# A change to a kernel

A Trainium2 kernel in raw Bass. Each change is traced through the code before it is run; then its result is given, and at the end why.

## The inputs

From the reference program:

~~~python
D_MODEL = 1024
BATCH = 1
SEQ = 512
DEPTH = 2
D_MIX = D_MODEL
N_MIXERS = 4
GROUP_WIDTH = D_MIX // N_MIXERS
N_GROUP_HEADS = 4
HEAD_DIM = GROUP_WIDTH // N_GROUP_HEADS
N_IN_SLICES = 10
D_IN = N_IN_SLICES * GROUP_WIDTH
LRU_CONV = 4
LRU_C = 8.0
HGRN_CHUNK = 64
POOL_WINDOWS = (2, 4, 8, 16)
SCONV_WIDTH = 3
D_FF = 2816
N_EXPERTS = 8
TOP_K = 2
D_FF_EXPERT = 3584
ROW_BLOCK = 128
NORM_EPS = 1e-6
HEAD_NORM_EPS = 1e-5
N_DENSE = (DEPTH + 1) // 2
N_MOE = DEPTH // 2
kernel_name = 'hybrid_lru_hgrn2_pool_sconv_moe'
F32 = jnp.float32
_drawn_inputs = setup_inputs
def setup_inputs(seed: int = 0) -> dict:
    key = jax.random.key(seed)
    ks = jax.random.split(key, 32)
    def nrm(k, shape, fan_in):
        return jax.random.normal(k, shape, F32) * (fan_in ** -0.5)
    u = jax.random.uniform(ks[9], (DEPTH, GROUP_WIDTH), F32, minval=0.9, maxval=0.999)
    a0 = u ** (1.0 / LRU_C)
    lru_lambda = jnp.log(a0) - jnp.log1p(-a0)
    return {
        'x': jax.random.normal(ks[0], (BATCH, SEQ, D_MODEL), F32),
        'w_in': nrm(ks[1], (DEPTH, D_MODEL, D_IN), D_MODEL),
        'w_out': nrm(ks[2], (DEPTH, D_MIX, D_MODEL), D_MIX),
        'lru_conv_w': nrm(ks[3], (DEPTH, LRU_CONV, GROUP_WIDTH), LRU_CONV),
        'lru_conv_b': 0.01 * jax.random.normal(ks[4], (DEPTH, GROUP_WIDTH), F32),
        'lru_w_a': nrm(ks[5], (DEPTH, N_GROUP_HEADS, HEAD_DIM, HEAD_DIM), HEAD_DIM),
        'lru_b_a': 0.01 * jax.random.normal(ks[6], (DEPTH, GROUP_WIDTH), F32),
        'lru_w_x': nrm(ks[7], (DEPTH, N_GROUP_HEADS, HEAD_DIM, HEAD_DIM), HEAD_DIM),
        'lru_b_x': 0.01 * jax.random.normal(ks[8], (DEPTH, GROUP_WIDTH), F32),
        'lru_lambda': lru_lambda,
        'hgrn_lower_bounds': 0.1 * jax.random.normal(ks[10], (DEPTH, GROUP_WIDTH), F32),
        'hgrn_norm_g': 1.0 + 0.02 * jax.random.normal(ks[11], (DEPTH, HEAD_DIM), F32),
        'pool_w': nrm(ks[12], (DEPTH, len(POOL_WINDOWS), HEAD_DIM, HEAD_DIM), HEAD_DIM),
        'pool_scale': 1.0 + 0.1 * jax.random.normal(ks[13], (DEPTH, GROUP_WIDTH), F32),
        'sconv_w': nrm(ks[14], (DEPTH, SCONV_WIDTH, GROUP_WIDTH), SCONV_WIDTH),
        'norm_mix_g': 1.0 + 0.02 * jax.random.normal(ks[15], (DEPTH, D_MODEL), F32),
        'norm_ffn_g': 1.0 + 0.02 * jax.random.normal(ks[16], (DEPTH, D_MODEL), F32),
        'ffn_w_gate': nrm(ks[17], (N_DENSE, D_MODEL, D_FF), D_MODEL),
        'ffn_w_up': nrm(ks[18], (N_DENSE, D_MODEL, D_FF), D_MODEL),
        'ffn_w_down': nrm(ks[19], (N_DENSE, D_FF, D_MODEL), D_FF),
        'moe_w_router': nrm(ks[20], (N_MOE, D_MODEL, N_EXPERTS), D_MODEL),
        'moe_w1': nrm(ks[21], (N_MOE, N_EXPERTS, D_MODEL, D_FF_EXPERT), D_MODEL),
        'moe_w3': nrm(ks[22], (N_MOE, N_EXPERTS, D_MODEL, D_FF_EXPERT), D_MODEL),
        'moe_w2': nrm(ks[23], (N_MOE, N_EXPERTS, D_FF_EXPERT, D_MODEL), D_FF_EXPERT),
        'final_norm_g': 1.0 + 0.02 * jax.random.normal(ks[24], (D_MODEL,), F32),
    }
def setup_inputs(seed=0):
    import zlib
    import numpy as np
    out = dict(_drawn_inputs(seed))
    spreads = {}
    factors = {'lru_b_a': 46.381,
     'lru_b_x': 50.467,
     'hgrn_lower_bounds': 4.547,
     'hgrn_norm_g': 3.12,
     'final_norm_g': 8.139}
    for name, (base, spread) in spreads.items():
        noise = np.random.default_rng([zlib.crc32(name.encode()), seed]).standard_normal(out[name].shape)
        drawn = base * np.exp(spread * noise) if base else spread * noise
        out[name] = __import__('jax').numpy.asarray(drawn.astype(out[name].dtype))
    for name, factor in factors.items():
        out[name] = (out[name] * factor).astype(out[name].dtype)
    return out
~~~

## The kernel

This version passes the check below. Parts that the changes do not touch are left out, as marked.

~~~python
from contextlib import ExitStack
import numpy as np
import concourse.bass as bass
from concourse import mybir
F32 = mybir.dt.float32
F32R = mybir.dt.float32r
I32 = mybir.dt.int32
U32 = mybir.dt.uint32
U8 = mybir.dt.uint8
ALU = mybir.AluOpType
ACT = mybir.ActivationFunctionType
AX = mybir.AxisListType
P = 128
D = 1024
KT = D // P
T = 512
NT = T // P
# ... lines 18 to 23 left out
NE = 8
# ... lines 25 to 30 left out
N_IN = len(ORDER)
N_OUT = D // GW
# ... lines 33 to 35 left out
MOE0 = LAYER1 + N_IN + N_OUT
CW = 512
EC = FE // CW
NW = P + 24
IP = 6 * EC
AHEAD = 4
TAIL = NW - P
# ... lines 43 to 48 stand in the diff
COLS = {}
_at = 0
for _name, _n in (("conv_w", 8), ("conv_b", 2), ("b_a", 2), ("b_x", 2), ("lam", 2), ("hlb", 4),
                  ("pool_scale", 2), ("sconv_w", 6), ("ramp", 32), ("norm_g", 256),
                  ("bd_a", 256), ("bd_x", 256), ("bd_p", 256)):
    COLS[_name] = _at
    _at += _n
NPAR = _at
MC_ONES, MC_LOWER, MC_IOTA, MC_ZERO, MC_TOK, MC_N, MC_E, MC_LIMIT = 0, 128, 256, 264, 272, 276, 404, 412
MC_ROW = MC_LIMIT + NE * NT
# ... lines 59 to 62 left out
def build(nc, x, w_in, w_out, w_gate, w_up, w_down, w_router, w1, w3, w2, norm_rows, params, ident,
          masks, moe_const, no_token, token_row, out):
    ctx = ExitStack()
    with ctx:
# ... lines 67 to 78 left out
        def sem(name):
            return ctx.enter_context(nc.semaphore(name))
# ... lines 81 to 114 left out
        mult = sb("mult", full)
# ... lines 116 to 143 left out
        xg = [sb(f"xg{i}", [P, D]) for i in range(2)]
# ... lines 145 to 147 left out
        chosen = at("chosen", [P, 2, T], F32R, xg0)
# ... lines 149 to 160 left out
        token_at = mcon[:, 0:T]
        wr = sb("wr", [P, KT, NE])
        idx = sb("idx", [P, MAX_BLOCKS + 1], U32)
        col = sb("col", [P, 2], U32)
        colf = sb("colf", [P, 2])
        slots = sb("slots", [P, NT, 2], U32)
        tokens = sb("tokens", [P, NT], U32)
        items = sb("items", [1, 64], I32)
        rt = sb("rt", [P, 20, NT * NE])
        assert base[0] <= nc.sbuf_usable_end
        ps = ctx.enter_context(nc.psum_tensor("ps", [P, 8, 512], F32))
# ... lines 172 to 177 left out
        w_hi_done = sem("w_hi_done")
        w_hi_half = sem("w_hi_half")
        w_lo_done = sem("w_lo_done")
        w_used = sem("w_used")
# ... lines 182 to 273 left out
        up_ps = sem("up_ps")
# ... lines 275 to 284 left out
        y_ps = sem("y_ps")
        ya_ready = sem("ya_ready")
        y_added = sem("y_added")
        yt_tr = sem("yt_tr")
        item_out = sem("item_out")
        y_stored = sem("y_stored")
        yacc_free = sem("yacc_free")
        mult_zeroed = sem("mult_zeroed")
        y_zeroed = sem("y_zeroed")
# ... lines 294 to 303 stand in the diff
        spread_done = sem("spread_done")
        out_stored = [sem(f"out_stored{i}") for i in range(2)]
        read_done = {FG: e_ready, Q: qf_ready, V: v_ready, A_X: ax_read, O_G: og_ready, A_G: ag_ready,
                     "gate": gates_ready, SC: sc_ready, SX: sx_read, SB: sb_read, PL: pl_read}
        def f32(ap):
            return ap.bitcast(F32)
        def pcol(name, i):
# ... lines 311 to 313 left out
        def output_done(eng, layer, key):
# ... lines 315 to 319 left out
            else:
                eng.wait_ge(w_used, layer * LAYER1 + ORDER.index(s) + 1)
# ... lines 322 to 328 left out
        def raw6(p):
            return raw[:, (MOE0 + p) % 3, :] if p % 6 < 3 else raw2[:, p % 6 - 3, :]
        def raw3(slot, k=KT):
            return raw[:, slot, :].rearrange("p (k n) -> p k n", k=k)
        block = ctx.enter_context(nc.Block())
        @block.sync
        def _(sp):
            for i in range(NT):
                sp.dma_start(h[:, i, :], x[0, i * P:(i + 1) * P, :]).then_inc(x_loaded[i], 16)
                if i == 1:
                    sp.dma_start(grow, norm_rows[0].partition_broadcast(P)).then_inc(grow_first, 16)
            def load(n, src, k=KT):
                if n >= 3:
                    sp.wait_ge(w_lo_done, n - 2)
# ... lines 343 to 345 left out
            for layer in range(DEPTH):
# ... lines 347 to 356 left out
                if layer == 0:
                    with sp.Fori(0, DC) as c:
                        for j in range(3):
                            n = DENSE0 + j
                            sp.wait_ge(w_lo_done, c * 3 + (n - 2))
# ... lines 362 to 370 left out
            def expert(n, e, first=False):
                def load_piece(p, c_, which):
                    kind, half = which
                    at_, slot = n * IP + p, p_static[0] % 6
                    if first and p_static[0] < 3:
                        sp.wait_ge(w_lo_done, MOE0 + p_static[0] - 2)
                    elif first and p_static[0] == 3:
                        sp.wait_ge(logits_turned, 1)
                    else:
                        sp.wait_ge(w_lo_done, at_ + (MOE0 - 5))
# ... lines 381 to 404 left out
            n_items = sp.value_load(items[0:1, 32:33], min_val=2, max_val=MAX_ITEMS)
            with sp.Fori(1, n_items) as n:
                expert(n, sp.value_load(items[0:1, bass.ds(n, 1)], min_val=0, max_val=NE - 1))
            for j in range(AHEAD):
                sp.wait_ge(w_lo_done, n_items * IP + (MOE0 + j - 5))
                sp.sem_inc(piece_early[j], 16)
                sp.sem_inc(piece_late[j], 16)
# ... lines 412 to 417 left out
        def _(pool):
# ... lines 419 to 427 left out
            pool.dma_start(grow, norm_rows[1].partition_broadcast(P)).then_inc(grow_loaded, 16)
            pool.wait_ge(w_used, DENSE0)
# ... lines 430 to 437 left out
            pool.dma_start(grow, norm_rows[2].partition_broadcast(P)).then_inc(grow_loaded, 16)
            pool.wait_ge(ds_done, 2)
            pool.dma_start(grow, norm_rows[3].partition_broadcast(P)).then_inc(grow_loaded, 16)
            pool.wait_ge(w_used, MOE0)
# ... lines 442 to 456 left out
            pool.dma_start(idx[:, :], by_block, allow_slow_non_contiguous=True).then_inc(idx_loaded, 16)
# ... lines 458 to 462 left out
            n_items = pool.value_load(items[0:1, 32:33], min_val=2, max_val=MAX_ITEMS)
            def gather(n, block, b):
                n_rows = (P, TAIL)[b]
                pool.tensor_copy(col[0:n_rows, b:b + 1], idx[0:n_rows, bass.ds(block + b, 1)]).then_inc(col_ready, 1)
                pool.wait_ge(col_ready, n * 2 + (b + 1))
                pool.nop(nofuse=True)
                pool.indirect_dma_start(xg[b][0:n_rows, :], None, hn_dram,
                                        bass.IndirectOffsetOnAxis(ap=col[0:n_rows, b:b + 1], axis=0)) \
                    .then_inc(xg_loaded[b], 16)
            with pool.Fori(0, n_items - 1) as n:
                pool.memset(yacc[:, :, :], 0.0).then_inc(yacc_free, 1)
                pool.memset(yturned[:, :, :], 0.0).then_inc(yacc_free, 1)
                block = pool.value_load(items[0:1, bass.ds(n + 17, 1)], min_val=0, max_val=MAX_BLOCKS - 1)
                for b in range(2):
                    pool.wait_ge(xt_tr, n * 2 + (b + 1))
                    gather(n, block, b)
                block = pool.value_load(items[0:1, bass.ds(n + 16, 1)], min_val=0, max_val=MAX_BLOCKS - 1)
                pool.wait_ge(item_out, n * 4 + 8)
                pool.nop(nofuse=True)
                pool.dma_start(y_dram[bass.ds(block * P, P), :], yacc[:, 0, :]).then_inc(y_stored, 16)
                pool.dma_start(y_dram[bass.ds(block * P + P, TAIL), :], yacc[0:TAIL, 1, :]).then_inc(y_stored, 16)
                pool.wait_ge(y_stored, n * 32 + 32)
                pool.nop(nofuse=True)
# ... lines 486 to 498 stand in the diff
                    if i:
                        pool.wait_ge(early_added, 2 * (i - 1) + j + 1)
                        pool.nop(nofuse=True)
# ... lines 502 to 522 stand in the diff
        def _(pe):
            def mm3(o_, lhi, llo, rhi, rlo, start, stop):
                pe.matmul(o_, lhi, rhi, start=start, stop=False)
                pe.matmul(o_, lhi, rlo, start=False, stop=False)
                return pe.matmul(o_, llo, rhi, start=False, stop=stop)
            def whi(n, k=KT):
                return w_his[:, n % 3, :].rearrange("p (k n) -> p k n", k=k)
            def wlo(n, k=KT):
                return w_los[:, n % 3, :].rearrange("p (k n) -> p k n", k=k)
            def spin(o_, n):
                for _ in range(n):
                    pe.transpose(o_, idt[:, :], idt[:, :])
            def norm_transposes(m):
                for i in range(NT):
                    if i >= 2 and m:
                        spin(ps[:, 0, i * P:(i + 1) * P], 4 * i - 5)
# ... lines 539 to 547 left out
            def project(layer, i):
                s, n = ORDER[i], layer * LAYER1 + i
                pe.wait_ge(*((w_lo_done, n + 1) if n else (first_lo, 1)))
                for u in range(2):
# ... lines 552 to 560 left out
                    else:
                        for k in range(KT):
                            if i == 0 and u == 0:
                                pe.wait_ge(in_lo, (2 * layer) * KT + k + 1)
                                if n == 0 and k == KT // 2:
                                    pe.wait_ge(w_lo_done, 1)
# ... lines 567 to 569 left out
                    last.then_inc((half_done, w_used)[u], 1)
# ... lines 571 to 601 left out
            def output(layer, j, tiles, ks, stop=False):
                n = layer * LAYER1 + N_IN + j
                for tt in tiles:
# ... lines 605 to 609 left out
                    if stop:
                        last.then_inc(w_used if tt == NT - 1 else out_done, 1)
            def o_of(hd, c):
                return ps[:, (7, 4)[hd % 2], c * P + (hd // 2) * HD:c * P + (hd // 2 + 1) * HD]
            def hgrn_tail(layer):
                first = layer * LAYER1 + N_IN
                pe.wait_ge(pl_read, 2 * (layer + 1))
                pe.wait_ge(w_lo_done, first + 1)
# ... lines 618 to 627 left out
                pe.wait_ge(w_lo_done, first + 2)
# ... lines 629 to 659 left out
                pe.wait_ge(w_lo_done, first + 3)
# ... lines 661 to 675 left out
                pe.wait_ge(w_lo_done, first + 4)
                output(layer, 3, range(NT), LRU_SCONV + POOLED + HGRN, stop=True)
            def dense_chunk(c):
                for j in range(2):
                    n = DENSE0 + j
                    pe.wait_ge(w_lo_done, c * 3 + (n + 1))
                    for ft in range(2):
# ... lines 683 to 688 left out
                        last.then_inc((gu_done, w_used)[ft], 1)
                n = DENSE0 + 2
                pe.wait_ge(w_lo_done, c * 3 + (n + 1))
                for pair in range(2):
                    for ft in range(2):
                        if pair == 0:
                            pe.wait_ge(hid_lo_ready, c * 2 + (ft + 1))
                        for t in range(2):
# ... lines 697 to 704 left out
                            if ft == 1:
                                last.then_inc(w_used if tt == NT - 1 else down_done, 1)
# ... lines 707 to 740 left out
            slot_hi = [w_his[:, (MOE0 + j) % 3, :] for j in range(3)] + [w_hi2[:, j, :] for j in range(3)]
            slot_lo = [w_los[:, (MOE0 + j) % 3, :] for j in range(3)] + [w_lo2[:, j, :] for j in range(3)]
            def up(b, kind, half, p, c_at, release):
                pe.wait_ge(w_lo_done, c_at + (MOE0 + p + 1))
# ... lines 745 to 750 left out
                if release:
                    last.then_inc(w_used, 1)
                elif half == 1:
                    last.then_inc((gate_ps, up_ps)[kind], 1)
# ... lines 755 to 761 left out
            def down(b, half, q, p, c_at, step, release):
# ... lines 763 to 769 left out
                for f in range(4):
                    if f % 2 == 0 and half == 0:
                        pe.wait_ge(w_lo_done, c_at + (MOE0 + p + f // 2 + 1))
# ... lines 773 to 776 left out
                if release:
                    last.then_inc(w_used, 2)
                else:
                    last.then_inc(y_ps, step)
# ... lines 781 to 792 left out
            def item_one(n):
# ... lines 794 to 815 left out
                pe.sem_inc(gate_ps, EC)
                pe.sem_inc(up_ps, EC)
                pe.sem_inc(yt_tr, 2)
            def pairs_of(t):
                return t.rearrange("p (a t) -> p a t", a=2)
            def turned_up(kind, f, p, c_at):
                bank = 4 * kind + f
                for k in range(KT):
                    hi_ = slot_hi[(p + k // 4) % 6].rearrange("p (k n) -> p k n", k=4)
                    lo_ = slot_lo[(p + k // 4) % 6].rearrange("p (k n) -> p k n", k=4)
                    if f == 0 and k % 4 == 0:
                        pe.wait_ge(w_lo_done, c_at + (MOE0 + p + k // 4 + 1))
# ... lines 828 to 831 left out
                if f == 1:
                    last.then_inc((gate_ps, up_ps)[kind], 1)
                elif f == 3:
                    last.then_inc(w_used, 2)
            def turned_down(d, p, c_at):
                bank = (4 + d) % 8
                for f in range(4):
                    if d == 0 and f % 2 == 0:
                        pe.wait_ge(w_lo_done, c_at + (MOE0 + p + f // 2 + 1))
# ... lines 841 to 846 left out
                if d == KT - 1:
                    last.then_inc(w_used, 2)
                elif d % 2:
                    last.then_inc(y_ps, 1)
            def item_turned(n):
# ... lines 852 to 889 left out
                pe.sem_inc(t_done, 2 * EC)
            spin(ps[:, 7, 0:P], 13)
# ... lines 892 to 898 left out
            spin(ps[:, 7, 0:P], 14)
            turned_next = pe.alloc_register("pe_turned_next")
            pe.wait_ge(items_ready, 1)
            n_items = pe.value_load(items[0:1, 32:33], min_val=2, max_val=MAX_ITEMS)
            pe.reg_load(turned_next, items[0:1, 48:49])
            with pe.Fori(0, n_items) as n:
                with pe.If(pe.snap(turned_next, min_val=0, max_val=1) > 0):
# ... lines 906 to 912 stand in the diff
                for half in range(2):
                    s_ = slice(half * 512, (half + 1) * 512)
                    if i == 0:
                        pe.wait_ge(last_lo_done, half + 1)
                    pe.matmul(ps[:, 2 * i + half, :], chosen[:, 0, to], last_hi[0][:, s_], start=True, stop=False)
                    pe.matmul(ps[:, 2 * i + half, :], chosen[:, 0, to], last_lo[0][:, s_], start=False, stop=False)
                for half in range(2):
# ... lines 920 to 922 left out
                    pe.matmul(ps[:, 2 * i + half, :], chosen[0:TAIL, 1, to], last_hi[1][0:TAIL, s_],
                              start=False, stop=False)
                    last = pe.matmul(ps[:, 2 * i + half, :], chosen[0:TAIL, 1, to], last_lo[1][0:TAIL, s_],
                                     start=False, stop=True)
                last.then_inc(spread_done, 1)
        @block.scalar
        def _(act):
            chain = [0]
            def link(ins):
                chain[0] += 1
                ins.then_inc(act_chain, 1)
                act.wait_ge(act_chain, chain[0])
            def round_piece(n):
                act.wait_ge(raw_loaded[n % 3], 16 * (n // 3 + 1))
                if n >= 3:
                    act.wait_ge(w_used, n - 2)
                act.activation(w_his[:, n % 3, :], raw[:, n % 3, :], ACT.Copy).then_inc(w_hi_done, 1)
# ... lines 940 to 955 left out
            def norm_evac(m):
                act.wait_ge(tr_done, 4 * (m + 1))
                for k in range(KT):
                    if m == 0 and k == KT // 2:
                        act.wait_ge(raw_loaded[0], 16)
                        act.activation(w_his[:, 0, PIECE // 2:PIECE], raw[:, 0, PIECE // 2:PIECE], ACT.Copy) \
                            .then_inc(w_hi_done, 1)
# ... lines 963 to 970 left out
            def mixers(layer):
# ... lines 972 to 1026 left out
                act.wait_ge(w_used, first + N_IN)
# ... lines 1028 to 1052 left out
            with act.Fori(0, DC) as c:
                def round_next(j):
                    n = DENSE0 + 3 + j
                    act.wait_ge(raw_loaded[n % 3], c * 16 + 16 * (n // 3 + 1))
                    act.wait_ge(w_used, c * 3 + (n - 2))
                    act.activation(w_his[:, n % 3, :], raw[:, n % 3, :], ACT.Copy).then_inc(w_hi_done, 1)
                round_next(-1)
                for ft in range(2):
                    if ft == 0:
                        act.wait_ge(gu_done, c * 2 + 1)
                    else:
                        act.wait_ge(w_used, c * 3 + (DENSE0 + 1))
# ... lines 1065 to 1073 left out
            slot_hi = [w_his[:, (MOE0 + j) % 3, :] for j in range(3)] + [w_hi2[:, j, :] for j in range(3)]
            def round_ahead(p, at_):
# ... lines 1076 to 1078 left out
                act.wait_ge(w_used, MOE0 if at_ is None else at_.pieces + (MOE0 + p - 5))
                act.activation(slot_hi[p % 6][:, 0:half], raw6(p)[:, 0:half], ACT.Copy).then_inc(w_hi_half, 1)
                act.wait_ge(piece_late[p % 6], landed)
                act.activation(slot_hi[p % 6][:, half:PIECE], raw6(p)[:, half:PIECE], ACT.Copy).then_inc(w_hi_done, 1)
            def silu_block(b, step):
                act.activation(gate_e, ps[:, 2 * b, :], ACT.Silu).then_inc(se_ready, step)
            def turned(b, q, step):
                act.wait_ge(t_done, q * 2 + (b + 1))
                act.activation(ht[:, :, 0, :], ps[:, 4, :].rearrange("p (f t) -> p f t", t=P), ACT.Copy) \
                    .then_inc(ht_hi_done, step)
            def turned_rows(b, n):
                act.wait_ge(xt_tr, n * 2 + (b + 1))
                if b == 0:
                    x_ = ps[:, 0:2, :].rearrange("p a (k t) -> p (a k) t", t=P)
                else:
                    x_ = ps[:, 2, 0:KT * TAIL].rearrange("p (k t) -> p k t", t=TAIL)
                act.activation(xt[:, :, 0, b * P:b * P + (P, TAIL)[b]], x_, ACT.Copy).then_inc(xt_hi_done, 1)
# ... lines 1096 to 1104 left out
            def gate_turned(q, pair):
                b = 2 * pair
                act.activation(gate_n[:, b:b + 2, :], ps[:, b:b + 2, 0:NW], ACT.Copy).then_inc(ga_ready, 1)
            def silu_turned(q, pair):
                act.wait_ge(gs_ready, q * 2 + (pair + 1))
                act.activation(gate_n[:, 2 * pair:2 * pair + 2, :], gate_n[:, 2 * pair:2 * pair + 2, :], ACT.Silu) \
                    .then_inc(se_ready, 1)
            def hidden_turned(q, at_, p):
                act.wait_ge(he_ready, q * 2 + 2)
                act.wait_ge(w_used, at_.pieces + (MOE0 + p))
                act.activation(ht_n[:, :, 0, :], hid_n, ACT.Copy).then_inc(ht_hi_done, 2)
# ... lines 1116 to 1118 left out
            act.activation(rt[:, 9, 4:8], rt[:, 9, 4:8], ACT.Exp).then_inc(par_act, 1)
# ... lines 1120 to 1125 left out
            n_items = act.value_load(items[0:1, 32:33], min_val=2, max_val=MAX_ITEMS)
            def item_one(n):
# ... lines 1128 to 1131 left out
                act.wait_ge(w_used, start_.pieces + (MOE0 + 2))
# ... lines 1133 to 1135 left out
                with act.Fori(0, EC - 1) as c:
# ... lines 1137 to 1140 left out
                    act.wait_ge(w_used, at_.pieces + (MOE0 + 6))
# ... lines 1142 to 1149 left out
            def item_turned(n):
# ... lines 1151 to 1156 left out
                act.wait_ge(w_used, start_.pieces + (MOE0 + 2))
# ... lines 1158 to 1163 left out
                with act.Fori(0, EC - 1) as c:
# ... lines 1165 to 1169 left out
                    act.wait_ge(w_used, at_.pieces + (MOE0 + 6))
# ... lines 1171 to 1180 left out
                act.wait_ge(yacc_free, n * 2 + 2)
# ... lines 1182 to 1186 left out
            with act.Fori(0, n_items) as n:
                turned_form = act.value_load(items[0:1, bass.ds(n + 48, 1)], min_val=0, max_val=1)
# ... lines 1189 to 1200 left out
        def _(dve):
            chain = [0]
            def link(ins):
                chain[0] += 1
                ins.then_inc(dve_chain, 1)
                dve.wait_ge(dve_chain, chain[0])
            def rest_piece(n):
                dve.wait_ge(w_hi_done, n + 1)
                dve.tensor_tensor(w_los[:, n % 3, :], raw[:, n % 3, :], f32(w_his[:, n % 3, :]), ALU.subtract) \
                    .then_inc(w_lo_done, 1)
# ... lines 1211 to 1239 left out
            def norm_evac(m):
                for k in range(KT):
                    if m == 0 and k == KT // 2:
                        dve.wait_ge(w_hi_done, 1)
                        dve.tensor_tensor(w_los[:, 0, PIECE // 2:PIECE], raw[:, 0, PIECE // 2:PIECE],
                                          f32(w_his[:, 0, PIECE // 2:PIECE]), ALU.subtract).then_inc(w_lo_done, 1)
# ... lines 1246 to 1251 left out
            def coefficients(layer):
# ... lines 1253 to 1261 left out
                dve.tensor_tensor(tmp[:, 4:6], lb1, tmp[:, 8:10], ALU.subtract).then_inc(par_dve, 1)
# ... lines 1263 to 1290 left out
            def level_exponents(layer, lv):
# ... lines 1292 to 1296 left out
                dve.tensor_tensor(e_right, right, mid, ALU.subtract).then_inc(ex_ready, 1)
# ... lines 1298 to 1319 left out
            def mixers(layer):
                first = layer * LAYER1
                if layer == 0:
                    norm(0)
                    dve.wait_ge(first_hi, 1)
                    dve.tensor_tensor(w_los[:, 0, 0:PIECE // 2], raw[:, 0, 0:PIECE // 2],
                                      f32(w_his[:, 0, 0:PIECE // 2]), ALU.subtract).then_inc(first_lo, 1)
# ... lines 1327 to 1349 left out
                for i in range(1, N_IN):
# ... lines 1351 to 1360 left out
                    if i == 8:
                        dve.wait_ge(xs_ready, LEVELS * (layer + 1))
                        last = decay[:, :, :].rearrange("p c (n t) -> p (c n) t", t=P)
                        dve.tensor_tensor(ex[1].rearrange("p c (n t) -> p (c n) t", t=P),
                                          last[:, :, P - 1:P].broadcast_to([P, CT * NT, P]), last,
                                          ALU.subtract).then_inc(gl_ready, 1)
# ... lines 1367 to 1420 left out
                    elif s == SB:
# ... lines 1422 to 1425 left out
                        dve.sem_inc(y_ready, 1)
                        dve.sem_inc(y_ready, 1)
# ... lines 1428 to 1501 left out
                for half in range(2):
                    s_ = slice(half * 512, (half + 1) * 512)
                    for tt in range(NT):
                        if tt < NT - 1:
                            dve.wait_ge(out_done, 3 * (4 * layer + 2 * half + 1) + tt + 1)
                        else:
                            dve.wait_ge(w_used, first + N_IN + 2 * half + 2)
# ... lines 1509 to 1525 left out
            dve.sem_inc(down_added, 4)
            def dense_chunk(c, last=False):
                def rest_next(j):
                    n = DENSE0 + 3 + j
                    dve.wait_ge(w_hi_done, c * 3 + (n + 1))
                    dve.tensor_tensor(w_los[:, n % 3, :], raw[:, n % 3, :], f32(w_his[:, n % 3, :]), ALU.subtract) \
                        .then_inc(w_lo_done, 1)
                rest_next(-1)
                for ft in range(2):
# ... lines 1535 to 1537 left out
                    else:
                        dve.wait_ge(w_used, c * 3 + (DENSE0 + 2))
# ... lines 1540 to 1545 left out
                for tt in range(NT):
# ... lines 1547 to 1553 left out
                    else:
                        dve.wait_ge(w_used, c * 3 + (DENSE0 + 3))
# ... lines 1556 to 1571 left out
            dve.tensor_tensor(wr_lo[:, :, :], wr[:, :, :], f32(wr_hi[:, :, :]), ALU.subtract).then_inc(wr_split, 1)
            norm_evac(3)
            dve.wait_ge(logits_turned, 1)
            dve.tensor_copy(fold[0:NE, :], ps[0:NE, 0, :]).then_inc(logits_copied, 1)
# ... lines 1576 to 1595 left out
            dve.tensor_tensor(rt[:, CH, :], rt[:, OH1, :], rt[:, OH2, :], ALU.add).then_inc(route_ready, 1)
            dve.tensor_tensor(rt[:, 9, 4:8], m2, m1, ALU.subtract).then_inc(route_ready, 1)
            slot_hi = [w_his[:, (MOE0 + j) % 3, :] for j in range(3)] + [w_hi2[:, j, :] for j in range(3)]
            slot_lo = [w_los[:, (MOE0 + j) % 3, :] for j in range(3)] + [w_lo2[:, j, :] for j in range(3)]
            def rest_ahead(p, at_):
                n, half = MOE0 + p, PIECE // 2
                dve.wait_ge(w_hi_half, p + 1 if at_ is None else at_ + (p + 1))
                dve.tensor_tensor(slot_lo[p % 6][:, 0:half], raw6(p)[:, 0:half], f32(slot_hi[p % 6][:, 0:half]),
                                  ALU.subtract)
                dve.wait_ge(w_hi_done, n + 1 if at_ is None else at_ + (n + 1))
                dve.tensor_tensor(slot_lo[p % 6][:, half:PIECE], raw6(p)[:, half:PIECE],
                                  f32(slot_hi[p % 6][:, half:PIECE]), ALU.subtract).then_inc(w_lo_done, 1)
            def picked_rows(j):
# ... lines 1609 to 1614 left out
                else:
                    dve.tensor_tensor(xt[:, 6:8, 1, :], ps[:, 2, 0:2 * NW].rearrange("p (k t) -> p k t", t=NW),
                                      f32(xt[:, 6:8, 0, :]), ALU.subtract).then_inc(xt_lo_done, 1)
# ... lines 1618 to 1642 left out
            def over_n(ap):
                return ap.unsqueeze(1).broadcast_to([1, 16, NE])
            n_row = mcon[0:1, MC_N:MC_N + 128].rearrange("p (n e) -> p n e", e=NE)
            e_row = mcon[0:1, MC_E:MC_E + NE]
            rest_of, turned_e, items_e, items_to = (rt[0:1, 17, 8 * i:8 * i + 8] for i in range(4))
            first_item, shift, last_item = (rt[0:1, 14, 8 * i:8 * i + 8] for i in range(3))
            flags = rt[0:1, 16, 8:24]
            link(dve.scalar_tensor_tensor(rest_of, blocks[0:1], -float(P), cnt[0:1], ALU.mult, ALU.add))
            link(dve.scalar_tensor_tensor(turned_e, rest_of, float(TAIL - P), over[0:1, :, 1], ALU.is_le, ALU.mult))
            link(dve.tensor_tensor(items_e, blocks[0:1], turned_e, ALU.subtract))
            link(dve.tensor_tensor_scan(items_to, items_e, zero_row[0:1], 0.0, ALU.add, ALU.add))
            link(dve.tensor_tensor(first_item, items_to, items_e, ALU.subtract))
            link(dve.tensor_tensor(shift, first_block[0:1], first_item, ALU.subtract))
            link(dve.tensor_scalar(last_item, items_to, -1.0, None, ALU.add))
            link(dve.tensor_tensor(w3v[0], n_row, over_n(first_item), ALU.is_ge))
            link(dve.tensor_tensor(w3v[1], n_row, over_n(items_to), ALU.is_ge))
            link(dve.tensor_tensor(w3v[0], w3v[0], w3v[1], ALU.subtract))
            link(dve.tensor_tensor(w3v[2], w3v[0], over_n(e_row), ALU.mult))
            link(dve.tensor_reduce(rt[0:1, 18, 0:16], w3v[2], AX.X, ALU.add))
            link(dve.tensor_tensor(w3v[1], w3v[0], over_n(shift), ALU.mult))
            link(dve.tensor_reduce(rt[0:1, 18, 16:32], w3v[1], AX.X, ALU.add))
            link(dve.tensor_tensor(rt[0:1, 18, 16:32], rt[0:1, 18, 16:32], n_row[:, :, 0], ALU.add))
            link(dve.tensor_tensor(w3v[3], n_row, over_n(last_item), ALU.is_equal))
            link(dve.tensor_tensor(w3v[3], w3v[3], over_n(turned_e), ALU.mult))
            link(dve.tensor_reduce(flags, w3v[3], AX.X, ALU.add))
# ... lines 1668 to 1673 stand in the diff
            picked_rows(1)
            rest_ahead(2, None)
            rest_ahead(3, None)
            dve.wait_ge(par_act, DEPTH + 1)
            g1, g2 = rt[:, 12, 0:4], rt[:, 12, 4:8]
            link(dve.tensor_scalar(rt[:, 12, 8:12], rt[:, 9, 4:8], 1.0, None, ALU.add))
            link(dve.reciprocal(g1, rt[:, 12, 8:12]))
            link(dve.tensor_tensor(g2, rt[:, 9, 4:8], g1, ALU.mult))
            starts, last_start, in_last = rt[:, 15, 8:16], rt[:, 15, 16:17], rt[:, 15, 20:24]
            g_last = rt[:, 12, 16:20]
            link(dve.scalar_tensor_tensor(starts, blocks, 0.0, first_block, ALU.is_gt, ALU.mult))
            link(dve.tensor_reduce(last_start, starts, AX.X, ALU.max))
            link(dve.tensor_scalar(last_start, last_start, float(P), None, ALU.mult))
# ... lines 1687 to 1693 stand in the diff
                    .then_inc(he_ready, step)
            def turned(b, q, step):
                dve.wait_ge(ht_hi_done, q * 2 + (b + 1))
                dve.tensor_tensor(ht[:, :, 1, :], ps[:, 4, :].rearrange("p (f t) -> p f t", t=P),
                                  f32(ht[:, :, 0, :]), ALU.subtract) \
                    .then_inc(ht_lo_done, step)
            def turned_rows(b, n):
                dve.wait_ge(xt_hi_done, n * 2 + (b + 1))
                if b == 0:
                    x_ = ps[:, 0:2, :].rearrange("p a (k t) -> p (a k) t", t=P)
                else:
                    x_ = ps[:, 2, 0:KT * TAIL].rearrange("p (k t) -> p k t", t=TAIL)
                t_ = slice(b * P, b * P + (P, TAIL)[b])
                dve.tensor_tensor(xt[:, :, 1, t_], x_, f32(xt[:, :, 0, t_]), ALU.subtract).then_inc(xt_lo_done, 1)
            def add(b, half, step):
                bank = ((5, 6), (7, 5))[b][half]
                s_ = slice(half * 512, (half + 1) * 512)
                dve.tensor_tensor(yacc[:, b, s_], yacc[:, b, s_], ps[:, bank, :], ALU.add).then_inc(y_added, step)
            def gate_turned(q, pair):
                dve.wait_ge(ga_ready, q * 2 + (pair + 1))
                b = 2 * pair
                dve.tensor_tensor(gate_n[:, b:b + 2, :], gate_n[:, b:b + 2, :], ps[:, b:b + 2, NW:2 * NW], ALU.add)                     .then_inc(gs_ready, 1)
            def hidden_turned(q, pair):
                b = 2 * pair
                dve.wait_ge(se_ready, q * 2 + (pair + 1))
                dve.tensor_tensor(hid_n[:, b:b + 2, :], gate_n[:, b:b + 2, :], ps[:, 4 + b:6 + b, 0:NW], ALU.mult)                     .then_inc(uv_ready, 1)
                dve.tensor_tensor(gate_n[:, b:b + 2, :], gate_n[:, b:b + 2, :], ps[:, 4 + b:6 + b, NW:2 * NW],
                                  ALU.mult).then_inc(us_ready, 1)
                dve.wait_ge(uv_ready, q * 2 + (pair + 1))
                dve.wait_ge(us_ready, q * 2 + (pair + 1))
                dve.tensor_tensor(hid_n[:, b:b + 2, :], hid_n[:, b:b + 2, :], gate_n[:, b:b + 2, :], ALU.add)                     .then_inc(he_ready, 1)
            def rest_turned(q):
                dve.wait_ge(ht_hi_done, q * 2 + 2)
                dve.tensor_tensor(ht_n[:, :, 1, :], hid_n, f32(ht_n[:, :, 0, :]), ALU.subtract) \
                    .then_inc(ht_lo_done, 2)
            def add_turned(q, pair):
                bank, d = (4 + 2 * pair) % 8, 2 * pair
                dve.tensor_tensor(yturned[:, d:d + 2, :], yturned[:, d:d + 2, :], ps[:, bank:bank + 2, 0:NW],
                                  ALU.add).then_inc(ya_ready, 1)
                dve.wait_ge(ya_ready, q * 4 + (pair + 1))
                dve.tensor_tensor(yturned[:, d:d + 2, :], yturned[:, d:d + 2, :], ps[:, bank:bank + 2, NW:2 * NW],
                                  ALU.add).then_inc(y_added, 1)
            dve.sem_inc(y_added, 4)
            dve.sem_inc(item_out, 4)
            n_items = dve.value_load(items[0:1, 32:33], min_val=2, max_val=MAX_ITEMS)
            def rows_complete(q):
                dve.wait_ge(y_added, q * 4 + 8)
                dve.sem_inc(item_out, 4)
                dve.sem_inc(gs_ready, 2 * EC)
                dve.sem_inc(us_ready, 2 * EC)
# ... lines 1744 to 1749 stand in the diff
                dve.wait_ge(w_used, n * IP + (MOE0 + 4))
                hidden(0, n * EC, 2)
                with dve.Fori(0, EC - 1) as c:
                    q, at_ = n * EC + c, n * IP + c * 6
                    rest_ahead(8, at_)
                    rest_ahead(9, at_)
                    turned(0, q, 2)
                    rest_ahead(10, at_)
                    rest_ahead(11, at_)
                    dve.wait_ge(w_used, at_ + (MOE0 + 8))
                    hidden(0, q + 1, 2)
                    rest_ahead(12, at_)
                    rest_ahead(13, at_)
                    dve.wait_ge(yacc_free, n * 2 + 2)
                    dve.wait_ge(y_ps, q * 3 + 3)
                    add(0, 0, 2)
                    dve.wait_ge(w_used, at_ + (MOE0 + 10))
                    add(0, 1, 2)
                q, at_ = n * EC + (EC - 1), n * IP + 6 * (EC - 1)
                turned(0, q, 2)
                for b in range(2):
                    turned_rows(b, n + 1)
                rest_ahead(8, at_)
                dve.wait_ge(y_ps, q * 3 + 3)
                add(0, 0, 2)
                rest_ahead(9, at_)
                dve.wait_ge(w_used, at_ + (MOE0 + 6))
                add(0, 1, 2)
                rows_complete(q)
            def item_turned(n):
# ... lines 1780 to 1784 left out
                dve.wait_ge(up_ps, n * EC + 1)
                hidden_turned(n * EC, 0)
                rest_ahead(7, n * IP)
                dve.wait_ge(w_used, n * IP + (MOE0 + 4))
                hidden_turned(n * EC, 1)
                rest_turned(n * EC)
                with dve.Fori(0, EC - 1) as c:
# ... lines 1792 to 1797 left out
                    dve.wait_ge(up_ps, q + 2)
                    hidden_turned(q + 1, 0)
                    rest_ahead(11, at_)
                    dve.wait_ge(w_used, at_ + (MOE0 + 8))
                    hidden_turned(q + 1, 1)
                    rest_ahead(12, at_)
                    dve.wait_ge(yacc_free, n * 2 + 2)
                    dve.wait_ge(y_ps, q * 3 + 1)
                    add_turned(q, 0)
                    for pair in (1, 2):
                        dve.wait_ge(y_ps, q * 3 + (pair + 1))
                        add_turned(q, pair)
                    dve.wait_ge(w_used, at_ + (MOE0 + 10))
                    add_turned(q, 3)
                    rest_turned(q + 1)
                    rest_ahead(13, at_)
                q, at_ = n * EC + (EC - 1), n * IP + 6 * (EC - 1)
                for b in range(2):
                    turned_rows(b, n + 1)
                rest_ahead(8, at_)
                for pair in range(3):
                    dve.wait_ge(y_ps, q * 3 + (pair + 1))
                    add_turned(q, pair)
# ... lines 1821 to 1832 stand in the diff
                s_ = slice(half * 512, (half + 1) * 512)
                dve.wait_ge(last_hi_done, half + 1)
                dve.tensor_tensor(last_lo[0][:, s_], yacc[:, 0, s_], f32(last_hi[0][:, s_]), ALU.subtract) \
                    .then_inc(last_lo_done, 1)
# ... lines 1837 to 1843 stand in the diff
                                         g_last[:, i:i + 1], h[:, i, :], ALU.mult, ALU.add).then_inc(h_ready, 1)
            spread(0)
            for i in range(NT):
                if i < NT - 1:
                    spread(i + 1)
                norm_var(4, i)
                norm_row(4, i)
_INS = ["x", "w_in", "w_out", "ffn_w_gate", "ffn_w_up", "ffn_w_down", "moe_w_router", "moe_w1",
        "moe_w3", "moe_w2", "norm_rows", "params", "ident", "masks", "moe_const", "no_token", "token_row"]
def lay_out(inputs):
    a = {k: np.ascontiguousarray(v) for k, v in inputs.items()}
# ... lines 1855 to 1900 left out
    a.update(norm_rows=norm_rows, params=np.stack(packed), ident=np.eye(P, dtype=np.float32), masks=masks,
             moe_const=mc, no_token=np.full(((MAX_BLOCKS + 1) * P, 1), T, np.uint32),
             token_row=np.arange(T, dtype=np.float32)[None, :])
# ... lines 1904 to 1917 left out
~~~

## The check

Each version is built for the chip and then run in the instruction-level simulator with its race detector on. The run must end, and the outputs must be finite and agree with the reference within bounds. A version can fail by a data race, a semaphore race, a deadlock, NaN or inf, wrong values, a read of memory that it has not written, or a refusal by the build. The simulator fills memory that was never written with NaN and refuses most reads of bytes that still belong to an earlier tile. The race detector takes semaphore waits and drains, with what follows from them, as order. Queue order serves between TensorE's matmuls and transposes, except in the row-tile case below; on another engine it does not order a compute instruction's write after an earlier compute instruction's read, whatever the distance. It also counts as data races, when nothing orders them, two engines on one PSUM bank and 32-partition quadrant, reads included; two matmuls from different row tiles of one tiling mode into one bank and quadrant; and two Pool instructions in which different Q7 cores both read or both write the same 16 partitions, the cores being counted from each operand's start partition. A wait on an engine's compute instruction covers its earlier compute instructions. Most reads of SBUF or PSUM bytes last written under another tensor's name are refused, padding included.

## Change 1, to the kernel above

~~~diff
--- before.py
+++ after.py
@@ -43,6 +43,7 @@
 MAX_BLOCKS = (2 * T + NE * (P - 1)) // P
 MAX_ITEMS = MAX_BLOCKS
 LEVELS = 8
+SPREAD_SPIN = 24
 LRU_SCONV, POOLED, HGRN = (6, 7, 0, 1), (4, 5), (2, 3)
 RING = [(s, u) for s in ORDER[:6] for u in range(2)] + [("gate", u) for u in range(4)] \
     + [(s, u) for s in ORDER[6:] for u in range(2)]
@@ -294,10 +295,10 @@
         comb_loaded = [sem(f"comb_loaded{i}") for i in range(8)]
         out_rows = sem("out_rows")
         token_rows = sem("token_rows")
+        columns_ready = sem("columns_ready")
         chosen_ready = sem("chosen_ready")
         gates_final = sem("gates_final")
         early_added = sem("early_added")
-        early_scaled = sem("early_scaled")
         tail_ready = sem("tail_ready")
         last_hi_done = sem("last_hi_done")
         last_lo_done = sem("last_lo_done")
@@ -486,13 +487,7 @@
             pool.memset(yacc[:, :, :], 0.0).then_inc(yacc_free, 1)
             pool.memset(yturned[:, :, :], 0.0).then_inc(yacc_free, 1)
             block = pool.value_load(items[0:1, bass.ds(n_items + 15, 1)], min_val=0, max_val=MAX_BLOCKS - 1)
-            pool.dma_start(token_at[:, :], token_row.partition_broadcast(P)).then_inc(token_rows, 16)
-            for b in range(2):
-                pool.tensor_copy(colf[:, b:b + 1], idx[:, bass.ds(block + b, 1)]).then_inc(chosen_ready, 1)
-            pool.wait_ge(chosen_ready, 2)
-            pool.wait_ge(token_rows, 16)
             pool.wait_ge(xt_tr, n_items * 2)
-            pool.wait_ge(gates_final, 1)
             pool.nop(nofuse=True)
             for i in range(NT):
                 for j in range(2):
@@ -502,21 +497,15 @@
                     pool.indirect_dma_start(xg[j][:, :], None, y_dram,
                                             bass.IndirectOffsetOnAxis(ap=slots[:, i, j:j + 1], axis=0)) \
                         .then_inc(comb_loaded[2 * i + j], 16)
-                for j in range(2):
-                    pool.wait_ge(comb_loaded[2 * i + j], 16)
-                    if j:
-                        pool.wait_ge(early_added, 2 * i + 1)
-                    pool.tensor_scalar(xg[j][:, :], xg[j][:, :], rt[:, 12, 4 * j + i:4 * j + i + 1], None, ALU.mult) \
-                        .then_inc(early_scaled, 1)
-                    pool.wait_ge(early_scaled, 2 * i + j + 1)
-                    pool.tensor_tensor(h[:, i, :], xg[j][:, :], h[:, i, :], ALU.add).then_inc(early_added, 1)
+                if i == 0:
+                    pool.dma_start(token_at[:, :], token_row.partition_broadcast(P)).then_inc(token_rows, 16)
+                    for b in range(2):
+                        pool.tensor_copy(colf[:, b:b + 1], idx[:, bass.ds(block + b, 1)]).then_inc(columns_ready, 1)
             pool.wait_ge(early_added, 2 * NT)
-            for b in range(2):
-                pool.tensor_scalar(chosen[:, b, :], token_at[:, :], colf[:, b:b + 1], None, ALU.is_equal) \
-                    .then_inc(chosen_ready, 1)
+            pool.nop(nofuse=True)
             pool.dma_start(growf[:, :], norm_rows[4].partition_broadcast(P)).then_inc(gain_loaded, 16)
             pool.wait_ge(gain_loaded, 16)
-            pool.wait_ge(chosen_ready, 4)
+            pool.wait_ge(chosen_ready, 2)
             for b in range(2):
                 pool.dma_start(token_at[0:1, b * 8:b * 8 + 8], token_row[:, 0:8]).then_inc(xg_loaded[b], 16)
         @block.tensor
@@ -906,7 +895,8 @@
                     item_turned(n)
                 with pe.Else():
                     item_one(n)
-            pe.wait_ge(chosen_ready, 4)
+            spin(ps[:, 0, 0:P], SPREAD_SPIN)
+            pe.wait_ge(chosen_ready, 2)
             pe.wait_ge(tail_ready, 1)
             for i in range(NT):
                 to = slice(i * P, (i + 1) * P)
@@ -1668,6 +1658,7 @@
             link(dve.tensor_scalar(rt[0:1, 18, 16:32], rt[0:1, 18, 16:32], float(MAX_BLOCKS - 1), None, ALU.min))
             link(dve.tensor_copy(items[0:1, 48:64], flags))
             link(dve.tensor_copy(items[0:1, 32:33], items_to[:, NE - 1:NE]))
+            link(dve.tensor_copy(items[0:1, 33:34], last_item[:, NE - 1:NE]))
             dve.tensor_copy(items[0:1, 0:32], rt[0:1, 18, :]).then_inc(items_ready, 1)
             dve.wait_ge(items_ready, 1)
             picked_rows(0)
@@ -1687,7 +1678,7 @@
             link(dve.tensor_scalar(in_last, rt[:, 16, 0:4], last_start, None, ALU.is_ge))
             link(dve.tensor_tensor(g_last, g1, g2, ALU.subtract))
             link(dve.tensor_tensor(g_last, g_last, in_last, ALU.mult))
-            dve.tensor_tensor(g_last, g_last, g2, ALU.add).then_inc(gates_final, 1)
+            link(dve.tensor_tensor(g_last, g_last, g2, ALU.add))
             def hidden(b, q, step):
                 dve.wait_ge(se_ready, q * 2 + (b + 1))
                 dve.tensor_tensor(hid_e, gate_e, ps[:, 2 * b + 1, :], ALU.mult) \
@@ -1744,6 +1735,22 @@
                 dve.sem_inc(uv_ready, 2 * EC)
                 dve.sem_inc(ga_ready, 2 * EC)
                 dve.sem_inc(ya_ready, 4 * EC)
+            def early_add(i):
+                dve.wait_ge(comb_loaded[i], 16)
+                if i % 2:
+                    dve.wait_ge(early_added, i)
+                dve.scalar_tensor_tensor(h[:, i // 2, :], xg[i % 2][:, :], (g1, g2)[i % 2][:, i // 2:i // 2 + 1],
+                                         h[:, i // 2, :], ALU.mult, ALU.add).then_inc(early_added, 1)
+            def none_ahead(p, at_):
+                dve.wait_ge(w_hi_done, at_ + (MOE0 + p + 1))
+                dve.sem_inc(w_lo_done, 1)
+            def build_chosen():
+                dve.wait_ge(early_added, 2 * NT)
+                dve.wait_ge(token_rows, 16)
+                dve.wait_ge(columns_ready, 2)
+                for b in range(2):
+                    dve.tensor_scalar(chosen[:, b, :], token_at[:, :], colf[:, b:b + 1], None, ALU.is_equal) \
+                        .then_inc(chosen_ready, 1)
             def item_one(n):
                 for p in range(4, 8):
                     rest_ahead(p, n * IP)
@@ -1821,12 +1828,108 @@
                 dve.wait_ge(w_used, at_ + (MOE0 + 6))
                 add_turned(q, 3)
                 rest_ahead(9, at_)
-            with dve.Fori(0, n_items) as n:
+            def item_one_last(n):
+                for p in range(4, 8):
+                    rest_ahead(p, n * IP)
+                dve.wait_ge(w_used, n * IP + (MOE0 + 4))
+                hidden(0, n * EC, 2)
+                for c in range(EC - 1):
+                    q, at_ = n * EC + c, n * IP + c * 6
+                    rest_ahead(8, at_)
+                    rest_ahead(9, at_)
+                    if 1 <= c <= NT:
+                        early_add(2 * (c - 1) + 0)
+                    turned(0, q, 2)
+                    rest_ahead(10, at_)
+                    rest_ahead(11, at_)
+                    if 1 <= c <= NT:
+                        early_add(2 * (c - 1) + 1)
+                    if c == EC - 2:
+                        build_chosen()
+                    dve.wait_ge(w_used, at_ + (MOE0 + 8))
+                    hidden(0, q + 1, 2)
+                    (rest_ahead if c < EC - 2 else none_ahead)(12, at_)
+                    (rest_ahead if c < EC - 2 else none_ahead)(13, at_)
+                    dve.wait_ge(yacc_free, n * 2 + 2)
+                    dve.wait_ge(y_ps, q * 3 + 3)
+                    add(0, 0, 2)
+                    dve.wait_ge(w_used, at_ + (MOE0 + 10))
+                    add(0, 1, 2)
+                q, at_ = n * EC + (EC - 1), n * IP + 6 * (EC - 1)
+                turned(0, q, 2)
+                for b in range(2):
+                    turned_rows(b, n + 1)
+                none_ahead(8, at_)
+                dve.wait_ge(y_ps, q * 3 + 3)
+                add(0, 0, 2)
+                none_ahead(9, at_)
+                dve.wait_ge(w_used, at_ + (MOE0 + 6))
+                add(0, 1, 2)
+                rows_complete(q)
+            def item_turned_last(n):
+                rest_ahead(4, n * IP)
+                gate_turned(n * EC, 0)
+                rest_ahead(5, n * IP)
+                gate_turned(n * EC, 1)
+                rest_ahead(6, n * IP)
+                dve.wait_ge(up_ps, n * EC + 1)
+                hidden_turned(n * EC, 0)
+                rest_ahead(7, n * IP)
+                dve.wait_ge(w_used, n * IP + (MOE0 + 4))
+                hidden_turned(n * EC, 1)
+                rest_turned(n * EC)
+                for c in range(EC - 1):
+                    q, at_ = n * EC + c, n * IP + c * 6
+                    rest_ahead(8, at_)
+                    gate_turned(q + 1, 0)
+                    rest_ahead(9, at_)
+                    if 1 <= c <= NT:
+                        early_add(2 * (c - 1) + 0)
+                    gate_turned(q + 1, 1)
+                    rest_ahead(10, at_)
+                    dve.wait_ge(up_ps, q + 2)
+                    hidden_turned(q + 1, 0)
+                    rest_ahead(11, at_)
+                    if 1 <= c <= NT:
+                        early_add(2 * (c - 1) + 1)
+                    if c == EC - 2:
+                        build_chosen()
+                    dve.wait_ge(w_used, at_ + (MOE0 + 8))
+                    hidden_turned(q + 1, 1)
+                    (rest_ahead if c < EC - 2 else none_ahead)(12, at_)
+                    dve.wait_ge(yacc_free, n * 2 + 2)
+                    dve.wait_ge(y_ps, q * 3 + 1)
+                    add_turned(q, 0)
+                    for pair in (1, 2):
+                        dve.wait_ge(y_ps, q * 3 + (pair + 1))
+                        add_turned(q, pair)
+                    dve.wait_ge(w_used, at_ + (MOE0 + 10))
+                    add_turned(q, 3)
+                    rest_turned(q + 1)
+                    (rest_ahead if c < EC - 2 else none_ahead)(13, at_)
+                q, at_ = n * EC + (EC - 1), n * IP + 6 * (EC - 1)
+                for b in range(2):
+                    turned_rows(b, n + 1)
+                none_ahead(8, at_)
+                for pair in range(3):
+                    dve.wait_ge(y_ps, q * 3 + (pair + 1))
+                    add_turned(q, pair)
+                dve.wait_ge(w_used, at_ + (MOE0 + 6))
+                add_turned(q, 3)
+                none_ahead(9, at_)
+            n_last = dve.value_load(items[0:1, 33:34], min_val=1, max_val=MAX_ITEMS - 1)
+            with dve.Fori(0, n_last) as n:
                 turned_form = dve.value_load(items[0:1, bass.ds(n + 48, 1)], min_val=0, max_val=1)
                 with dve.If(turned_form > 0):
                     item_turned(n)
                 with dve.Else():
                     item_one(n)
+            with dve.Fori(n_last, n_items) as n:
+                turned_form = dve.value_load(items[0:1, bass.ds(n + 48, 1)], min_val=0, max_val=1)
+                with dve.If(turned_form > 0):
+                    item_turned_last(n)
+                with dve.Else():
+                    item_one_last(n)
             dve.wait_ge(item_out, n_items * 4 + 4)
             dve.sem_inc(tail_ready, 1)
             for half in range(2):
@@ -1837,7 +1940,6 @@
             dve.wait_ge(last_hi_done, 3)
             dve.tensor_tensor(last_lo[1][0:TAIL, :], yacc[0:TAIL, 1, :], f32(last_hi[1][0:TAIL, :]), ALU.subtract) \
                 .then_inc(last_lo_done, 1)
-            dve.wait_ge(early_added, 2 * NT)
             def spread(i):
                 dve.wait_ge(spread_done, i + 1)
                 dve.scalar_tensor_tensor(h[:, i, :], ps[:, 2 * i:2 * i + 2, :].rearrange("p a d -> p (a d)"),
~~~

### Trace

1. The hunks, in order.
 - `SPREAD_SPIN = 24` is a new constant.
 - Semaphore `columns_ready` is added and `early_scaled` is removed.
 - Pool's tail loses the early `token_at` load, the `colf` copies, the `gates_final` wait, the scale/add pair and the `chosen` comparison. The load and copies now sit under `i == 0`. The final wait becomes `chosen_ready` 2.
 - PE spins 24 transposes into `ps[:, 0, 0:P]` and then waits `chosen_ready` 2.
 - DVE writes `items[0:1, 33:34]` from `last_item`.
 - `g_last` is linked instead of incrementing `gates_final`.
 - DVE gains `early_add`, `none_ahead`, `build_chosen` and two unrolled last-item bodies.
 - DVE's item loop is split at `n_last`.
 - The `early_added` wait before `spread` is removed.

2. Does the split loop run each item once? `last_item` is `items_to - 1`, so column 33 holds n_items-1. `items` is [1, 64]; the neighbouring writes cover 0:32, 32:33 and 48:64, so column 33 is free. The copy is linked before `items_ready`. With 2 to 15 items, `n_last` is 1 to 14, inside its bounds. The first loop runs 0..n_last-1 and the second runs one trip with n = n_items-1. The counts agree with the other engines.

3. Early adds. EC = 3584/512 = 7, so c runs 0..5. At c=1, `early_add(0)` and `early_add(1)` wait `comb_loaded[0]` and `[1]`. At c=4, indices 6 and 7 run, for a total of 8 = 2*NT.
 - Pool at i=1, j=0 waits `early_added` 1, which frees `xg[0]`; j=1 waits 2, which frees `xg[1]`. At i=3 the waits are 5 and 6.
 - The odd add waits `early_added` i, so its read of the same `h` tile is ordered after the even add. An even add uses a fresh `h` tile.
 - `g1` and `g2` were linked on DVE. The buffers are SBUF, fp32, all 128 partitions, in one start quadrant, so the operands are legal.

4. Can this block? Pool's gathers follow `xt_tr` n_items*2. Since `turned_rows(b, n + 1)` waits (n+1)*2+b+1, that value is reached at the end of the item before last. DVE waits for the gathers only in the last item. Pool's earlier stores depend on earlier items only. There is no cycle here.

5. `build_chosen` runs at c = 5 and waits `early_added` 8, `token_rows` 16 and `columns_ready` 2. Pool issues the load and copies after the i=0 gathers, before its i=1 waits, so these arrive. `chosen` is placed at `xg0`; its former reader, `early_add(6)`, is covered by count 8. `token_at` lies over `mcon`; its load is now issued later than before, so the routing reads gain distance. Two comparisons bring `chosen_ready` to 2, matching PE and Pool.

6. The last transposes. `turned_rows(b, n + 1)` still needs dummy rows, released by Pool's closing `xg_loaded` DMAs after `chosen_ready` 2. DVE reaches `build_chosen` in trip c=5, before its first wait for those rows. Pool's small write into `token_at` follows the comparisons' completion. The order still closes.

7. `none_ahead`. At c=5, `at_` = n*42+30. Pieces 10 and 11 become 40 and 41, the last real ones; 12 and 13 are 42 and 43, the first past the end. The final 8 and 9 are 44 and 45. SP's closing waits run to n_items*42+MOE0-2, that is 40 pieces into the last item, met by `rest_ahead(9)`. ACT's rounding pieces are all still waited for, and no real remainder is skipped.

8. Could `dve.sem_inc(w_lo_done, 1)` overtake `rest_ahead(11)`? The Trainium skill's PSUM page says a sequencer increment follows dispatch of earlier instructions, not completion. In `item_turned_last`, `hidden_turned` waits `uv_ready` after piece 11, which covers it. In `item_one_last`, `hidden` has no such self wait. PE's last down needs count 42. `build_chosen` follows piece 11 on DVE; its completion reaches Pool through `chosen_ready`, then `xg_loaded`, then PE's dummy transposes. If these precede the last down, as DVE's `turned_rows` before `add` suggests, piece 11 has completed before that wait. PE's exact order is in lines left out, so this suspicion keeps a remainder.

9. The spin. It writes bank 0 before `tail_ready`, while the old first write to bank 0 came after it. ACT and DVE read banks 0 and 1 in `turned_rows(0, n + 1)`.
 - In the turned form, PE has to transpose `yturned` after the final `y_added`, which covers DVE's reads. ACT's reads are covered through `xt_hi_done`, which DVE waits on. The banks of those output transposes are not printed.
 - In the plain form, the visible last down depends on `turned` and not on `turned_rows`. Whether PE waits `xt_lo_done` before leaving the item is in lines left out. No printed line proves a conflict, and none excludes it.

10. `spread` reads `h` without its old wait. `build_chosen` held DVE on `early_added` 8 in either last body, so the removed wait was redundant. `g_last` stays on DVE and is linked. `gates_final` has no remaining waiter in the printed code. Removing Pool's scaling also removes every use of `early_scaled`.

11. `growf` is still loaded after `early_added` 8, now with a `nop` between. Pool's copies into `colf` read `idx` with a block register loaded before the loop. DVE reads `colf` after `columns_ready` 2.

12. Weighing. Arithmetic, buffer reuse, trip counts and progress all close. The riskiest new access is the bank 0 spin, followed by the sequencer increment of `w_lo_done`. The line that closes the largest new reuse, `chosen` over `xg0`, is `dve.wait_ge(early_added, 2 * NT)`. A failure would most likely be a data race on bank 0, but the printed lines do not establish it. A narrow pass is forecast.

Verdict before the run: it passes the check (chance of passing: 57 in 100).

### Result

The version failed with a semaphore race.

~~~text
SemaphoreRace: DVE (I-8468) increments semaphore 117:w_lo_done from 397 to 398 and is not ordered after SP (I-522)'s wait for it >= 394, which can be met by DVE (I-8424) (incremented it to 394) and also by this update: on hardware the wait may pass after either.
~~~

## Trying a fix

Step 8 suspected this increment. DVE I-8468 is likely `none_ahead(12)`, taking `w_lo_done` from 397 to 398; SP I-522 is likely the closing wait, 394. Sequencer `sem_inc` can overtake DVE I-8424's increment to 394. An engine instruction must carry it, at all four pieces.

~~~diff
--- before.py
+++ after.py
@@ -1744,5 +1744,6 @@
             def none_ahead(p, at_):
                 dve.wait_ge(w_hi_done, at_ + (MOE0 + p + 1))
-                dve.sem_inc(w_lo_done, 1)
+                dve.tensor_tensor(slot_lo[p % 6][:, 0:1], raw6(p)[:, 0:1], f32(slot_hi[p % 6][:, 0:1]),
+                                  ALU.subtract).then_inc(w_lo_done, 1)
             def build_chosen():
                 dve.wait_ge(early_added, 2 * NT)
~~~

The increment now belongs to a one-column subtraction behind the real remainders, so it comes after the increments that SP counted. Its operands are a subset of those `rest_ahead` uses for the same piece, and the `w_hi_done` wait covers both halves. Counts stay the same and no space is added. The main risk is the bank 0 spin of step 9, which this first fault may have hidden. Chance of passing: 66 in 100.

The patched version failed with a data race.

~~~text
PsumBankConflict: PSUM bank conflict (core 0): PE WRITE(ps) and the earlier Activation READ(ps) both use PSUM bank 0, partitions 0-31, and nothing orders them: the earlier instruction is Activation instruction #1165 and engine PE is only synchronized with Activation instructions through #1164. Two engines may not access one 2048-byte PSUM bank within the same 32-partition quadrant at the same time, reads included and whether or not their bytes overlap (here partitions 0-127 on Activation and 0-127 on PE): the bank is one single-ported RAM per partition and the hardware does not arbitrate. On trn2 the NEFF runs to completion and NRT reports TRAINIUM_NC_ERROR_TYPE_PSUM_COLLISION (NRT_EXEC_COMPLETED_WITH_ERR, code 1004), a colliding read can return corrupted data and a colliding Activation or DVE write is mostly dropped; measured for every pairing of a PE write, an Activation read or write and a DVE read or write in one block, clean across quadrants and across banks. Order the two with a semaphore wait, or put them on different banks. (neuron-cc's scheduler fences such pairs, in a pass 
~~~

### A second try, on top of the first

The first fault is gone; the run now reaches one it hid. PE's write into bank 0 is likely `spin(ps[:, 0, 0:P], SPREAD_SPIN)`, the doubt of step 9. Activation #1165 is likely the read of `ps[:, 0:2, :]` in its last `turned_rows(0, n + 1)`; PE is synchronized only through #1164. Change 1 put the spin before `pe.wait_ge(tail_ready, 1)`; the first bank 0 matmul still follows it. The spin needs order after ACT's and DVE's reads of these rows. In the plain form, DVE waits `xt_hi_done`, subtracts, adds and waits `y_added` before it increments `item_out`; `tail_ready` follows `item_out`. A wait on `xt_hi_done` alone would leave DVE's read uncovered. So the spin moves behind `tail_ready`.

~~~diff
--- before.py
+++ after.py
@@ -896,7 +896,7 @@
                 with pe.Else():
                     item_one(n)
-            spin(ps[:, 0, 0:P], SPREAD_SPIN)
             pe.wait_ge(chosen_ready, 2)
             pe.wait_ge(tail_ready, 1)
+            spin(ps[:, 0, 0:P], SPREAD_SPIN)
             for i in range(NT):
                 to = slice(i * P, (i + 1) * P)
~~~

The 24 transposes now start where the kernel that passed first touched bank 0 in its tail, and the spread's matmuls follow them in PE's queue. No count changes, and neither `tail_ready` nor `chosen_ready` depends on the spin, so no cycle arises. The risk is that the old matmuls also had `last_lo_done` before them, and that the turned form's end is left out. A third hidden fault, in the early adds or in `chosen`, is less likely. Chance of passing: 82 in 100.

The patched version passed the check.

The run, not repeated on a chip, confirms both patches together. The first cures the increment's race; "must carry it" in the first cause is too strong, since a DVE wait for the earlier remainders' completion would also do. The second orders more than needed: `tail_ready` also covers the last output adds. It gives up the spin's overlap with that wait. In the plain form, by the printed lines, waits for the completion of both `turned_rows(0, n + 1)` reads could replace it. In the turned form they would not be enough by themselves: `add_turned(q, 2)` reads bank 0 after them, and the lines in which ACT and PE finish that form are left out. That `tail_ready` covers the turned form too therefore rests on left-out lines.

## Why change 1 failed

The Trainium skill's PSUM page settles the first fault: a sequencer instruction waits only for the dispatch of earlier engine instructions. Before the change, `rest_ahead` put these increments on a `tensor_tensor`, which signals on completion, in DVE's order.

The same page gives the second rule: two engines must not access one PSUM bank and quadrant at once, reads included. Before the change, `tail_ready` and `last_lo_done` stood before PE's first write of bank 0 in the tail.

Harm from the early increment on a chip is not shown. SP's closing waits only release dummy piece counts. PE's last down likely waits for rows that DVE feeds after the last real remainder, but its lines are left out. The bank collision would be a real one if the two accesses met: the page records an error and wrong data in the read.

The trace in hindsight. Step 8 asked the right question, "Could `dve.sem_inc(w_lo_done, 1)` overtake `rest_ahead(11)`?", and saw that `item_one_last` has "no such self wait". It then leaned on "If these precede the last down", a later chain that cannot order an increment already issued, and it tested PE alone. SP's closing waits ask for counts made by pieces 36 to 39 of the last item; the first bare increment belongs to piece 42. Step 7 named `rest_ahead(9)` as meeting the last of them, but did not ask whether a later increment could help meet it too.

Step 9 named the second fault and left it open, and step 12 ranked it first. Both were right to suspect bank 0; the message of the second run shows that it raced with ACT's read. Two open orders, each without a printed wait to close it, did not support the forecast of a narrow pass. The patched version closes both.

To carry over. When an increment moves from an engine instruction to `sem_inc` on a semaphore that the same engine also raises on completion, look for an order that puts it after the earlier increments that a wait counts, or after that wait itself, and test every waiter of that semaphore, not only the data consumer. When a PSUM write moves ahead of a wait, find what else orders it after each other engine's last access, read or write, to that bank and quadrant.
